# Reworked cross-partition square sums (two-stage row sums with a ones block and a transpose) and a rewritten tail for the last output block

A Trainium2 kernel in Tile, reviewed for correctness before it was run.

## The reference

~~~python
import math
import jax, jax.numpy as jnp
from jax import lax
import numpy as np
D_MODEL = 1024
BATCH = 1
SEQ = 2048
DEPTH = 1
MEM_LEN = 256
ATT_WIDTH = D_MODEL // 2
HEAD_DIM = 64
N_ATT_HEADS = ATT_WIDTH // HEAD_DIM
CONV_WIDTH = D_MODEL - ATT_WIDTH
CONV_K = 3
DILATED_PATTERNS = ((128, 1), (512, 4), (2048, 16))
N_MEM_HEADS = 4
MEM_HEAD_DIM = D_MODEL // N_MEM_HEADS
D_FF = 4 * D_MODEL
NORM_EPS = 1e-6
NEG_INF = -1e30
IN_COLS = 3 * ATT_WIDTH + 3 * CONV_WIDTH
kernel_name = "hybrid_dilated_attn_shortconv_block"
def rms_norm(x, g):
    xf = x.astype(jnp.float32)
    y = xf * lax.rsqrt(jnp.mean(xf * xf, axis=-1, keepdims=True) + NORM_EPS)
    return (y * g.astype(jnp.float32)).astype(x.dtype)
def dilated_window_attention(q, k, v, window, dilation):
    b, s, h, e = q.shape
    steps = window // dilation
    span = steps * dilation
    s_pad = -(-s // span) * span
    nb = s_pad // span
    pad = ((0, 0), (0, s_pad - s), (0, 0), (0, 0))
    def blocks(t):
        return jnp.pad(t, pad).reshape(b, nb, steps, dilation, h, e)
    def with_prev(t):
        prev = jnp.pad(t, ((0, 0), (1, 0), (0, 0), (0, 0), (0, 0), (0, 0)))[:, :-1]
        return jnp.concatenate([prev, t], axis=2)
    qb = blocks(q)
    kk = with_prev(blocks(k))
    vv = with_prev(blocks(v))
    scale = 1.0 / math.sqrt(e)
    scores = jnp.einsum('bnqrhe,bnkrhe->bnrhqk', qb, kk).astype(jnp.float32) * scale
    i = jnp.arange(steps)[:, None]
    j = jnp.arange(2 * steps)[None, :]
    band = (j >= i) & (j <= i + steps)
    has_prev = (jnp.arange(nb) > 0)[:, None, None]
    valid = band[None] & (has_prev | (j[None] >= steps))
    scores = jnp.where(valid[None, :, None, None], scores, NEG_INF)
    lse = jax.nn.logsumexp(scores, axis=-1)
    p = jnp.exp(scores - lse[..., None]).astype(v.dtype)
    o = jnp.einsum('bnrhqk,bnkrhe->bnqrhe', p, vv)
    o = o.reshape(b, s_pad, h, e)[:, :s]
    lse = jnp.transpose(lse, (0, 1, 4, 2, 3)).reshape(b, s_pad, h)[:, :s]
    return o, lse
def short_gated_conv(bg, cg, xc, conv_w):
    u = cg * xc
    up = jnp.pad(u, ((0, 0), (CONV_K - 1, 0), (0, 0)))
    s = u.shape[1]
    conv = sum(up[:, tap:tap + s] * conv_w[tap] for tap in range(CONV_K))
    return bg * conv
def hybrid_mixer(h, w_in, conv_w, g_attn_out, g_conv_out, w_out):
    b, s, _ = h.shape
    proj = h @ w_in
    q, k, v, bg, cg, xc = jnp.split(proj, 6, axis=-1)
    q = q.reshape(b, s, N_ATT_HEADS, HEAD_DIM)
    k = k.reshape(b, s, N_ATT_HEADS, HEAD_DIM)
    v = v.reshape(b, s, N_ATT_HEADS, HEAD_DIM)
    outs, lses = [], []
    for window, dilation in DILATED_PATTERNS:
        o, lse = dilated_window_attention(q, k, v, window, dilation)
        outs.append(o)
        lses.append(lse)
    mix_w = jax.nn.softmax(jnp.stack(lses, axis=0), axis=0)
    attn = jnp.einsum('pbsh,pbshe->bshe', mix_w, jnp.stack(outs, axis=0).astype(jnp.float32))
    attn = attn.astype(h.dtype).reshape(b, s, ATT_WIDTH)
    conv = short_gated_conv(bg, cg, xc, conv_w)
    merged = jnp.concatenate([rms_norm(attn, g_attn_out), rms_norm(conv, g_conv_out)], axis=-1)
    return merged @ w_out
def memory_cross_attention(h, mem_n, w_q_mem, w_kv_mem, w_o_mem):
    b, s, _ = h.shape
    q = (h @ w_q_mem).reshape(b, s, N_MEM_HEADS, MEM_HEAD_DIM)
    kv = mem_n @ w_kv_mem
    k, v = jnp.split(kv, 2, axis=-1)
    k = k.reshape(b, MEM_LEN, N_MEM_HEADS, MEM_HEAD_DIM)
    v = v.reshape(b, MEM_LEN, N_MEM_HEADS, MEM_HEAD_DIM)
    scores = jnp.einsum('bshe,bmhe->bhsm', q, k).astype(jnp.float32) / math.sqrt(MEM_HEAD_DIM)
    p = jax.nn.softmax(scores, axis=-1).astype(v.dtype)
    o = jnp.einsum('bhsm,bmhe->bshe', p, v).reshape(b, s, D_MODEL)
    return o @ w_o_mem
def squared_relu_mlp(h, w_up, w_down):
    a = jax.nn.relu(h @ w_up)
    return (a * a) @ w_down
def setup_inputs(seed: int = 0) -> dict:
    key = jax.random.key(seed)
    ks = jax.random.split(key, 17)
    f32 = jnp.float32
    def dense(k, fan_in, shape, gain=1.0):
        return jax.random.normal(k, shape, f32) * (gain * fan_in ** -0.5)
    def gain(k, n):
        return 1.0 + 0.02 * jax.random.normal(k, (n,), f32)
    return {
        "x": jax.random.normal(ks[0], (BATCH, SEQ, D_MODEL), f32),
        "mem": jax.random.normal(ks[1], (BATCH, MEM_LEN, D_MODEL), f32),
        "g_mix": gain(ks[2], D_MODEL),
        "w_in": dense(ks[3], D_MODEL, (D_MODEL, IN_COLS)),
        "conv_w": dense(ks[4], CONV_K, (CONV_K, CONV_WIDTH)),
        "g_attn_out": gain(ks[5], ATT_WIDTH),
        "g_conv_out": gain(ks[6], CONV_WIDTH),
        "w_out": dense(ks[7], D_MODEL, (D_MODEL, D_MODEL), 0.5),
        "g_xattn": gain(ks[8], D_MODEL),
        "g_mem": gain(ks[9], D_MODEL),
        "w_q_mem": dense(ks[10], D_MODEL, (D_MODEL, D_MODEL)),
        "w_kv_mem": dense(ks[11], D_MODEL, (D_MODEL, 2 * D_MODEL)),
        "w_o_mem": dense(ks[12], D_MODEL, (D_MODEL, D_MODEL), 0.5),
        "g_mlp": gain(ks[13], D_MODEL),
        "w_up": dense(ks[14], D_MODEL, (D_MODEL, D_FF)),
        "w_down": dense(ks[15], D_FF, (D_FF, D_MODEL), 0.5),
        "g_final": gain(ks[16], D_MODEL),
    }
def reference(x, mem, g_mix, w_in, conv_w, g_attn_out, g_conv_out, w_out,
              g_xattn, g_mem, w_q_mem, w_kv_mem, w_o_mem,
              g_mlp, w_up, w_down, g_final):
    for _ in range(DEPTH):
        x = x + hybrid_mixer(rms_norm(x, g_mix), w_in, conv_w, g_attn_out, g_conv_out, w_out)
        x = x + memory_cross_attention(rms_norm(x, g_xattn), rms_norm(mem, g_mem),
                                       w_q_mem, w_kv_mem, w_o_mem)
        x = x + squared_relu_mlp(rms_norm(x, g_mlp), w_up, w_down)
    return rms_norm(x, g_final)
_drawn_inputs = setup_inputs
def setup_inputs(seed=0):
    import zlib
    import numpy as np
    out = dict(_drawn_inputs(seed))
    spreads = {}
    factors = {'g_mix': 3.424,
     'g_attn_out': 8.0,
     'g_conv_out': 8.0,
     'g_xattn': 8.0,
     'g_mem': 8.0,
     'g_mlp': 4.941,
     'g_final': 2.866}
    for name, (base, spread) in spreads.items():
        noise = np.random.default_rng([zlib.crc32(name.encode()), seed]).standard_normal(out[name].shape)
        drawn = base * np.exp(spread * noise) if base else spread * noise
        out[name] = __import__('jax').numpy.asarray(drawn.astype(out[name].dtype))
    for name, factor in factors.items():
        out[name] = (out[name] * factor).astype(out[name].dtype)
    return out
~~~

## The kernel before

This version passed the check below.

Parts that the change does not touch are left out, as marked.

~~~python
import concourse.bass as bass
from concourse import mybir
F32 = mybir.dt.float32
F32R = mybir.dt.float32r
AF = mybir.ActivationFunctionType
OP = mybir.AluOpType
AX = mybir.AxisListType
PSUM = bass.MemoryType.PSUM
T, D, FF, J = 2048, 1024, 4096, 256
KC = D // 128
NTB = T // 512
HT = 1024
EPS = 1e-6
NEG = -1e30
NPAGE, NW, NS = 20, 6, 8
def f(ap):
    return ap.bitcast(F32)
class Later:
    def __init__(self):
        self.t, self.n, self.todo = 0, 0, []
    def at(self, d, fn, *args):
        self.todo.append((self.t + d, self.n, fn, args))
# ... lines 23 to 35 left out
def _body(tc, a, out):
    nc = tc.nc
    pe, dve, act, pool, sp = nc.tensor, nc.vector, nc.scalar, nc.gpsimd, nc.sync
    cp = tc.alloc_tile_pool(name="const", bufs=1)
    dp = tc.alloc_tile_pool(name="dram", bufs=1, space=bass.MemoryType.DRAM)
    mp = tc.alloc_tile_pool(name="main", bufs=1)
    pp = tc.alloc_tile_pool(name="psum", bufs=1, space=PSUM)
    lt = Later()
    later, tick = lt.at, lt.tick
    def page(shape, dt=F32):
        return mp.tile(shape, dt, name="pg", tag="pg", bufs=NPAGE)
    def w4(shape, dt=F32):
        return mp.tile(shape, dt, name="w4", tag="w4", bufs=NW)
    def s2(shape, dt=F32):
        return mp.tile(shape, dt, name="s2", tag="s2", bufs=NS)
    def bank(shape=(128, 512)):
        return pp.tile(list(shape), F32, name="ps", tag="ps", bufs=8)
    def const(name, shape):
        t = cp.tile(shape, F32, name=name)
        sp.dma_start(t, a[name])
        return t
    vd = dp.tile([3, T, 512], F32, name="vd")
    qkd = dp.tile([4, 4, 128, T], F32, name="qkd")
    bgd = dp.tile([NTB, 128, 4, 512], F32, name="bgd")
    ud = dp.tile([2, 128, 4, 512], F32, name="ud")
    cvd = dp.tile([4, 128, T], F32, name="cvd")
    atd = dp.tile([4, 128, T], F32, name="atd")
    x1d = dp.tile([KC, 128, T], F32, name="x1d")
    aqd = dp.tile([2, 2, 128, 4, 512], F32, name="aqd")
    wbd = dp.tile([2, 2, 128, 4, 512], F32, name="wbd")
    LSUM, RSUM = {1: -2, 2: -1, 3: 0, 7: 6, 11: 10}, {9: 8}
    smd = {g: {p: dp.tile([128, 4, 512], F32, name=f"smd{g + 2}_{p}") for p in ((4, 5, 6, 7) if g == 8 else (3, 5, 6, 7))} for g in (-2, -1, 0, 6, 8, 10)}
    ptd = dp.tile([2, 2, 2, 128, 4, 512], F32, name="ptd")
    x2d = dp.tile([KC, 128, T], F32, name="x2d")
    memd = dp.tile([128, KC, J], F32, name="memd")
    mzd = dp.tile([4, 2, 3, 2, T], F32, name="mzd")
    btd = dp.tile([4, 3, 2, T], F32, name="btd")
    def rsqrt(dst, src, n, width):
        tmp = cp.tile([128, 32], F32, name="tmp", bufs=2)
        ms, s, r, t = (tmp[:, i * n:(i + 1) * n] for i in range(4))
        dve.tensor_scalar(ms, src, 1.0 / width, EPS, OP.mult, OP.add)
        act.activation(s, ms, AF.Sqrt)
        dve.reciprocal(r, s)
        dve.tensor_tensor(t, r, r, OP.mult)
        dve.tensor_tensor(t, t, ms, OP.mult)
        dve.tensor_scalar(t, t, -0.5, 1.5, OP.mult, OP.add)
        dve.tensor_tensor(dst, r, t, OP.mult)
    def rows(acc):
        st = bank()
        parts = [x[:, j * 128:j * 128 + 128] for x in acc for j in range(x.shape[1] // 128)]
        n = acc[0].shape[1] // 128
        for j in range(n):
            for i in range(len(acc)):
                pe.matmul(st[:, j:j + 1], parts[i * n + j], ones, start=i == 0, stop=i == len(acc) - 1)
        return st[:, :n]
    def bcast(r):
        rb = bank()
        n = r.shape[1]
        for j in range(n):
            pe.transpose(rb[:, j * 128:j * 128 + 128], r[:, j:j + 1].to_broadcast([128, 128]), ident)
        return rb[:, :n * 128]
    def rvec():
        return cp.tile([128, 8], F32, name="rvec", bufs=4)
    class Weights:
        def __init__(self, srcs):
            self.srcs, self.raw = srcs, {}
        def load(self, i):
            if i >= len(self.srcs) or i in self.raw:
                return
            i -= i % 2
            t = page([128, 2, KC, 128])
            for j in range(2):
                self.raw[i + j] = t[:, j]
                sp.dma_start(t[:, j], self.srcs[i + j].rearrange("p (k c) -> p k c", k=KC))
        def get(self, i):
            for d in range(7):
                self.load(i + d)
            return self.raw[i]
    order = (1, 2, 6, 7, 4, 5, 3)
    QUAD = [(0, 0), (0, 1), (1, 0), (1, 1)]
    DST = {1: (0, 0), 2: (0, 0), 6: (0, 1), 7: (1, 1), 4: (1, 0), 5: (1, 1), 3: (0, 1)}
    DONE = (2, 4, 5, 3)
    KIND = dict(enumerate(["vg", "ux", "qk"] * 2 + [None] * 2 + ["w", "w", "s", "s", "o", "o"] + ["up", "down"] * 8, -2))
    NS_ = len(KIND) - 2
    KEEP = {g: kd in ("ux", "qk", "up") or g == 1 for g, kd in KIND.items()}
    BQ = {g: {} for g in KIND}
    WQ, WP, OP_, S2_, TS, C = {}, {}, {}, {}, {}, {}
    LOOK = 4
    WHOLE = {(-2, 1), (-2, 2), (0, 2), (6, 2), (6, 4), (19, 4)}
    bk, pss, OUT = {}, {}, {}
    WSUM = ({3: (-1, 5), 2: (-1, 5), 1: (14, 16), 4: (18, 20)}, {3: (-1, 3), 2: (0, 4), 1: (10, 14), 4: (18, 20)})
    OSUM = ({3: (0, 2), 2: (0, 2), 4: (6, 8), 1: (10, 12)}, {3: (6, 8), 4: (11, 12), 1: (15, 16)})
# ... lines 128 to 288 left out
    for g in KIND:
        if KIND[g]:
            for fn, tab in ((w_sum, WSUM[KEEP[g]] if g not in LSUM else {}), (o_sum, OSUM[KEEP[g]] if g not in RSUM else {})):
                for i, ds in tab.items():
                    for m, d in enumerate(ds):
                        if g == 6 and i in (2, 3):
                            d = (2, 5)[m] if fn is w_sum else (3, 4)[m]
                        if fn is o_sum and i == 4 and not KEEP[g] and (g, 2) in WHOLE:
                            d += 3
                        if g == -2 and i in (2, 3):
                            d = (5 if fn is w_sum else 4) + m
                        if g == -2 and fn is o_sum and i == 4:
                            d = 8 + 2 * m
                        put(28 * g + d, fn, g, i, m)
        if KIND[g] and g + 1 < NS_ and KIND[g + 1]:
            if g + 1 in LSUM:
                for i, p in enumerate(order):
                    after(28 * g + 18 + 4 * i, s_load, g + 1, p)
            else:
                for d, q in ((13, (0, 0)), (19, (1, 1)), (21, (1, 0)), (22, (0, 1))):
                    after(28 * g + d, w_load, g + 1, *q)
    def ahead(n):
        for fn, *args in plan.pop(n, ()):
            fn(*args)
    def behind(n):
        for fn, *args in post.pop(n, ()):
            fn(*args)
    def done(n):
        g, r = divmod(n, 28)
        OUT[KIND[g]](g, order[r // 4], r % 4, pss.pop(n))
    def step(n, prev=True):
        if prev:
            done(n - 1)
        ahead(n)
        pss[n] = mlp_mm(n)
        behind(n)
        tick()
    def mlp_mm(n, cols=slice(0, 512), mid=None):
        r = n % 28
        p, m = order[r // 4], r % 4
        if cols.start == 0:
            if p in (1, 2, 5):
                bk[p, m] = bank()
        ps = bk[{6: 1, 7: 1, 4: 1, 3: 5}.get(p, p), m][:, cols]
        if (n // 28, p) in WHOLE:
            return whole_mm(n, p, m, ps)
        wt, o = WP[n], OP_[n // 4]
        if KIND[n // 28] == "vg" and m > 1:
            for t in range(2):
                ts = slice((2 * m - 4 + t) * 128, (2 * m - 3 + t) * 128)
                for k in range(4):
                    for j, (l, x) in enumerate(((0, 0), (0, 1), (1, 0))):
                        pe.matmul(ps[:, t * 256:t * 256 + 256], o[x][:, k, ts], wt[l][:, k],
                                  start=t == k == j == 0 and p in (1, 2, 5), stop=k == 3 and j == 2, skip_group_check=True)
            return ps
        for k in range(4):
            for j, (l, x) in enumerate(((0, 0), (0, 1), (1, 0))):
                pe.matmul(ps, wt[l][:, m % 2, k * 128:k * 128 + 128], o[x][:, k, cols], start=k == 0 and j == 0 and p in (1, 2, 5),
                          stop=k == 3 and j == 2, skip_group_check=True)
            if mid and k == 1:
                mid()
        return ps
    def whole_mm(n, p, m, ps):
        g, x = n // 28, OP_[n // 4]
        first = p in (1, 2, 5)
        for t in range(2 if g == -2 and m > 1 else 1):
            for k in range(4):
                if g == -2 and m > 1:
                    b = 2 * m - 4 + t
                    pe.matmul(ps[:, t * 256:t * 256 + 256].rearrange("p (j c) -> p j c", j=2), x[:, k, b * 128:b * 128 + 128],
                              WQ[g, 0, p - 1][:, 2:4, k * 128:k * 128 + 128],
                              start=t == k == 0, stop=k == 3, skip_group_check=True)
                else:
                    pe.matmul(ps, w_src2(g, p, m // 2 * 2)[:, m % 2, k * 128:k * 128 + 128], x[:, k] if g == -2 else x[k],
                              start=first and k == 0, stop=k == 3, skip_group_check=True)
        return ps
    def half(hf, j):
        return slice(hf * HT + j * 512, hf * HT + j * 512 + 512)
    acc_ = {}
    def square(key, y):
        sq = s2([128, 2, 512])
        act.activation(sq, y, AF.Square)
        if key not in acc_:
            acc_[key] = sq
        else:
            later(1, dve.tensor_tensor, acc_[key], acc_[key], sq, OP.add)
    def sums(key):
        return rows([acc_[key][:, i] for i in range(2)])
    def dma(dst, src):
        sp.dma_start(dst, src)
    XH = [{}, {}]
    BQ.update({-1: XH[0], 0: XH[0], 1: XH[1], 2: XH[1], 3: XH[1]})
    XR, rx, rbx = BQ[-2], {}, {}
    def h_load(to, hf, i, j):
        to[i, j] = page([128, 4, 512])
        sp.dma_start(to[i, j], a["xT"][:, 4 * i:4 * i + 4, half(hf, j)])
    WQ[-2, 0, 0] = page([128, 4, 512])
    XR[0, 0] = page([128, 4, 512])
    g_mix = cp.tile([128, KC], F32, name="g_mix")
# ... lines 388 to 390 left out
        if k == 0:
            sp.dma_start(g_mix, a["g_mix"])
    for m in range(1, 4):
        sp.dma_start(WQ[-2, 0, 0][:, m], a["w_in"][m, :, :512])
    ones = cp.tile([128, 1], F32, name="ones")
    dve.memset(ones, 1.0)
    dummy = cp.tile([128, 1], F32, name="dummy")
    act.activation(dummy, ones, AF.Sqrt)
    WQ[-2, 0, 1] = page([128, 4, 512])
    sp.dma_start(WQ[-2, 0, 1][:, 0], a["w_in"][0, :, 512:])
    h_load(XR, 0, 1, 0)
    for m in range(1, 4):
        sp.dma_start(WQ[-2, 0, 1][:, m], a["w_in"][m, :, 512:])
# ... lines 404 to 407 left out
    for m in range(4):
        sp.dma_start(WQ[-2, 1, 1][:, m], a["w_in"][4 + m, :, 512:])
    ident = const("ident", [128, 128])
    g_ac = const("g_ac", [128, KC])
    g_x = const("g_xattn", [128, KC])
    g_mem = const("g_mem", [128, KC])
    g_mlp = const("g_mlp", [128, KC])
    g_fin = const("g_final", [128, KC])
    cw = const("conv_w", [128, 4, 3])
    r1 = cp.tile([128, 16], F32, name="r1")
    r1s = cp.tile([128, 16], F32, name="r1s")
    ss2 = cp.tile([128, 16], F32, name="ss2")
    rc = cp.tile([128, 16], F32, name="rc")
    X01 = XR[0, 1]
    def x_half():
        XR[0, 1] = page([128, 4, 512])
        for k in range(4):
            act.activation(XR[0, 1][:, k], X01[:, k], AF.Copy, scale=g_mix[:, k:k + 1])
    def h_sq(hf, i, j, k):
        x = XH[1][i, j] if hf else X01 if (i, j) == (0, 1) else XR[i, j]
        square(("x", hf, j), x[:, 2 * k:2 * k + 2])
    def h_rows(hf, j):
        st = sums(("x", hf, j))
        rx[hf, j] = rvec()
# ... lines 432 to 444 left out
    def store_v(b, i, vs):
        a_, rr = divmod(b, 4)
        cs = slice(i * 256, i * 256 + 256)
        sp.dma_start(vd[2, b * 128:b * 128 + 128, cs], vs)
        sp.dma_start(vd[1].rearrange("(n rr a u) c -> rr a n u c", n=4, rr=4, a=4)[rr, a_][:, :, cs], vs)
        sp.dma_start(vd[0].rearrange("(n r u) c -> r n u c", n=16, r=16)[b][:, :, cs], vs)
    def vg_out(g, p, m, ps):
        i, j = DST[p]
        if (g, i, j) not in C:
            C[g, i, j] = page([128, 4, 512])
        c = C[g, i, j][:, m]
        if p in (1, 6, 7, 4):
            act.activation(c, ps, AF.Copy)
        else:
            dve.tensor_tensor(c, ps, c, OP.add)
        if p in DONE:
            later(9 if g < 0 and p == 2 else 1, vg_done, g, i, j, m)
    def vg_done(g, i, j, m):
        hf = (g + 2) // 3
        c = C[g, i, j]
        if m < 2:
            if m == 1:
                if hf == 0:
                    dve.tensor_tensor(c[:, 0:2], c[:, 0:2], rbx[0, j].unsqueeze(1).to_broadcast([128, 2, 512]), OP.mult)
                later(1, dma, bgd[2 * hf + j, :, 2 * i:2 * i + 2], c[:, 0:2])
            return
        for t in range(2):
            b = 2 * m - 4 + t
            vs = c[:, m, t * 256:t * 256 + 256]
            if hf == 0:
                act.activation(vs, vs, AF.Copy, scale=rx[0, j][:, b:b + 1])
            later(1, store_v, hf * 8 + j * 4 + b, i, vs)
    for i, j, d in ((0, 0, 2), (1, 0, 6), (1, 1, 8), (0, 1, 10)):
        for k in range(2):
            after(V0 + d + k, h_sq, 0, i, j, k)
    for d, fn, j in ((10, h_rows, 0), (13, h_rb, 0), (13, h_rows, 1), (16, h_rb, 1)):
        after(V0 + d, fn, 0, j)
    for hf, n, q in ((0, V0, {(0, 0): 12, (1, 0): 16, (1, 1): 19, (0, 1): 21}),
                     (1, 0, {(0, 0): 5, (1, 0): 7, (1, 1): 15, (0, 1): 17})):
        for (i, j), d in q.items():
            after(n + d, h_load, XH[hf], hf, i, j)
        for i, j, ds in ((0, 0, (17, 18, 19, 20)), (1, 0, (21, 22, 23, 24)), (1, 1, (26, 26, 27, 27)), (0, 1, (28, 28, 29, 30))):
            for k in range(4):
                after(n + ds[k], h_scale, hf, i, j, k)
        for k in range(2):
            after(n + 30 + 2 * k, h_sum, hf, k)
    for i, j, d in ((0, 0, 8), (1, 0, 10), (1, 1, 18), (0, 1, 20)):
        for k in range(2):
            after(d + k, h_sq, 1, i, j, k)
    for d, fn, j in ((14, h_rows, 0), (16, h_rb, 0), (23, h_rows, 1), (25, h_rb, 1)):
        after(d, fn, 1, j)
    U, BG, CY = {}, {}, {}
    def ux_out(g, p, m, ps):
        hf = (g + 1) // 3
        i, j = DST[p]
        if i == 0 or j:
            if (g, i, j) not in C:
                C[g, i, j] = page([128, 4, 512])
            c = C[g, i, j][:, m]
        if p in (1, 6, 7):
            act.activation(c, ps, AF.Copy)
        elif p == 4:
            c = C[g, 0, 0][:, m]
            dve.tensor_tensor(c, ps, c, OP.mult)
        else:
            dve.tensor_tensor(c, ps, c, OP.add)
            if p == 3 and m % 2:
                c = C[g, 0, 1][:, m - 1:m + 1]
                dve.tensor_tensor(c, c, C[g, 1, 1][:, m - 1:m + 1], OP.mult)
        if p in (4, 3) and m == 3:
            U[hf, j] = C[g, 0, j]
            if hf == 0:
                later(1, dma, ud[j], U[hf, j])
    def qk_split(g, i, j, m, src):
        n = src.shape[1] if len(src.shape) == 3 else 1
        if m % 2 == 0:
            bk["k"] = page([128, 2, 2, 512], F32R)
        hi, lo = (bk["k"][:, :, l] if n == 2 else bk["k"][:, m % 2, l] for l in range(2))
        act.activation(hi, src, AF.Copy)
        later(1, dve.tensor_tensor, lo, src, f(hi), OP.subtract)
        for m_ in range(m, m + n):
            for l in range(2):
                later(1 + l, dma, qkd[m_, 2 * i + l, :, half(g // 3, j)], f(bk["k"][:, m_ % 2, l]))
    def qk_out(g, p, m, ps):
        i, j = DST[p]
# ... lines 530 to 537 left out
        else:
            dve.tensor_tensor(c, ps, c, OP.add)
            if m % 2:
                qk_split(g, i, j, m - 1, C[g, i, j][:, m - 1:m + 1])
# ... lines 542 to 548 left out
    def u_edge():
        U["e"] = [None] * 4
        t_ = s2([128, 4, 2, 128])
        dve.memset(t_[:, :, :, 0:1], 0.0)
        for c in range(4):
            dve.tensor_copy(t_[:, c, :, 1:128], U[1, 1][:, c].rearrange("p (r u) -> p r u", u=128)[:, 2:4, 0:127])
            U["e"][c] = t_[:, c].rearrange("p r u -> p (r u)")
    def conv(hf, j, c):
        tb = 2 * hf + j
# ... lines 558 to 560 left out
        before = U[(tb - 1) // 2, (tb - 1) % 2][:, c] if tb else U["e"][c]
        act.activation(y, u, AF.Copy, scale=cw[:, c, 2:3])
        for i in (1, 0):
            later(2 - i, conv_tap, y, u, before[:, before.shape[1] - 256 + 128 * i:], cw[:, c, i:i + 1])
        if c % 2:
            y = CY[tb][:, c - 1:c + 1]
            later(2, dve.tensor_tensor, y, y, BG[hf, j][:, c - 1:c + 1], OP.mult)
            later(3, square, ("c", tb), y)
        if c == 3:
            later(3, dma, cvd[:, :, half(hf, j)].rearrange("c p t -> p c t"), CY[tb])
            later(9, conv_rows, tb)
    def conv_tap(y, u, before, w):
        n = before.shape[1]
        dve.scalar_tensor_tensor(y[:, n:], u[:, :512 - n], w, y[:, n:], op0=OP.mult, op1=OP.add)
        dve.scalar_tensor_tensor(y[:, :n], before, w, y[:, :n], op0=OP.mult, op1=OP.add)
    def conv_rows(tb):
        rsqrt(rc[:, tb * 4:tb * 4 + 4], sums(("c", tb)), 4, 512)
    for n, fn, *args in ((57, u_load, 0), (57, u_load, 1), (58, bg_load, 0, 1), (80, bg_load, 1, 0), (95, bg_load, 1, 1),
                         (111, u_edge), (106, u_load, 0), (108, bg_load, 0, 0)):
        after(n, fn, *args)
    for (hf, j), ds in {(0, 1): (60, 63, 66, 70), (1, 0): (85, 88, 91, 94), (1, 1): (103, 105, 107, 109),
                        (0, 0): (117, 118, 119, 121)}.items():
        for c in range(4):
            after(ds[c], conv, hf, j, c)
    mem = {}
    def mem_load(src):
        mem["x"] = page([128, KC, J])
        sp.dma_start(mem["x"], src)
    def mk(k):
        return mem["x"][:, k]
    def mem_sum(k):
        square("mem", mem["x"][:, 4 * k:4 * k + 4].rearrange("p (a b) c -> p a (b c)", a=2))
    def mem_rows():
        st = rows([acc_["mem"][:, i // 2, i % 2 * J:i % 2 * J + J] for i in range(4)])
        mem["r"] = rvec()
        rsqrt(mem["r"][:, :2], st, 2, D)
    def mem_scale(k):
        if k == 0:
            mem["rb"] = bcast(mem["r"][:, :2])
        dve.scalar_tensor_tensor(mk(k), mk(k), g_mem[:, k:k + 1], mem["rb"], op0=OP.mult, op1=OP.mult)
        if k == 7:
            later(2, dma, memd, mem["x"])
    WS2 = Weights([a["w_kv"][i] for i in range(8)] + [a["w_qT"][i] for i in range(8)])
    for n, fn, *args in ((32, mem_load, a["memT"]), (40, mem_rows), (94, mem_load, memd),
                         (98, WS2.load, 0), (106, WS2.load, 2), (109, WS2.load, 4)):
        after(n, fn, *args)
    for k in range(2):
        after(34 + 2 * k, mem_sum, k)
    for k in range(KC):
        after(41 + k, mem_scale, k)
    for n in range(V0 - 4, V0):
        ahead(n)
    for n in range(V0, 4 * 28):
        step(n, n > V0)
    done(4 * 28 - 1)
    K, QT, VT = {}, {}, {}
    def load_q(pr):
        for h in range(2):
            QT[pr, 2, h] = t_ = page([128, T], F32R)
            for l in range(2):
                sp.dma_start(f(t_[l * 64:l * 64 + 64]), qkd[pr, l, h * 64:h * 64 + 64])
    def order_q(pr, pat, b):
        h, b = divmod(b, 4)
        if b == 0:
            QT[pr, pat, h] = page([128, T], F32R)
        src, to = f(QT[pr, 2, h])[:, b * 512:b * 512 + 512], QT[pr, pat, h]
        if pat:
            to = to.rearrange("p (n rr a u) -> p a rr n u", n=4, rr=4, a=4)[:, b]
            pool.tensor_copy(to, src.rearrange("p (rr n u) -> p rr n u", rr=4, n=4))
        else:
            to = to.rearrange("p (n b r u) -> p b r n u", n=16, b=4, r=4)[:, b]
            src = src.rearrange("p (r n u) -> p r n u", r=4, n=16)
            if b % 2:
                act.activation(to, src, AF.Copy)
            else:
                dve.tensor_copy(to, src)
    def load_k(pr, h, i):
        K[pr, h, i] = t_ = page([128, T], F32R)
# ... lines 639 to 653 left out
    QO = (0, 2, 4, 6, 8, 9, 11, 13)
    def halves(t_, pat):
        if pat == 1:
            return t_.rearrange("p (a h u) -> p h a u", a=4, h=2)
        return t_.rearrange("p (r h u) -> p h r u", r=16, h=2)
    def first(pat, b):
        return pat == 2 or (pat == 1 and b < 4) or (pat == 0 and b == 0)
    def qk(i):
        pr, pat, b = units[i]
        if pat == 2 and b == 0:
            stat[pr] = cp.tile([128, 2, 96], F32, name="stat", bufs=2)
# ... lines 665 to 677 left out
        S = bank()
        SP = s2([128, 2, 512])
# ... lines 680 to 739 left out
    def pv(i):
# ... lines 741 to 747 left out
        V = VT[pr, pat]
# ... lines 749 to 802 left out
    def comb_tb(pr, tb, eng, bts):
        ts = slice(tb * 512, tb * 512 + 512)
        N = [NT[pr, i] for i in range(3)]
# ... lines 806 to 850 left out
    def y_sum(i, tb):
# ... lines 852 to 855 left out
        else:
# ... lines 857 to 859 left out
            later(1, dve.tensor_tensor, acc_["y_", i, tb], acc_["y_", i, tb], sq, OP.add)
    def y_rows(i, tb):
        d = yb[i, tb]
        st = sums(("y_", i, tb))
# ... lines 864 to 876 left out
    A = {}
# ... lines 878 to 925 left out
    WS = Weights([a["w_kv"][i] for i in range(8, 16)] + [a["w_o"][i] for i in range(8)])
# ... lines 927 to 945 left out
    R = {}
    def r_load(g, i, j):
        R[g, i, j] = page([128, 4, 512])
        ts = half(g % 2, j)
        sp.dma_start(R[g, i, j], a["xT"][:, 4 * i:4 * i + 4, ts] if g < 8 else
                     x1d[4 * i:4 * i + 4, :, ts].rearrange("k p t -> p k t"))
    def x1_rows(tb, key):
        st = sums(key)
        rsqrt(r1[:, tb * 4:tb * 4 + 4], st, 4, D)
        dve.tensor_scalar(r1s[:, tb * 4:tb * 4 + 4], r1[:, tb * 4:tb * 4 + 4], -1.0 / 16, None, OP.mult)
        dve.tensor_scalar(r1[:, tb * 4:tb * 4 + 4], r1[:, tb * 4:tb * 4 + 4], 1.0 / 16, None, OP.mult)
    def x2_rows(tb, key):
        dve.tensor_copy(ss2[:, tb * 4:tb * 4 + 4], sums(key))
    def res_out(g, p, m, ps):
        t = g % 2
        i, j = DST[p]
        y = R[g, i, j][:, m]
        dve.tensor_tensor(y, ps, y, OP.add)
        if p in DONE:
            if m % 2:
                square((g, j), R[g, i, j][:, m - 1:m + 1])
            if m == 3:
                later(1, dma, (x1d if g < 8 else x2d)[4 * i:4 * i + 4, :, half(t, j)].rearrange("k p t -> p k t"), R[g, i, j])
            if (p, m) in ((4, 3), (3, 3)):
                later(6, x1_rows if g < 8 else x2_rows, 2 * t + j, (g, j))
    PT = {}
    def b_load(g, i, j):
        BQ[g][i, j] = page([128, 4, 512])
        sp.dma_start(BQ[g][i, j], aqd[i, j] if g < 10 else ptd[g - 10, i, j])
    def soft_out(g, p, m, ps):
        i, j = DST[p]
        if (g, i, j) not in C:
            C[g, i, j] = page([128, 4, 512])
        P = C[g, i, j][:, m]
        if p in (1, 6, 7):
            act.activation(P, ps, AF.Copy)
            return
        c = g % 2 * 8 + i * 4 + m
        sm = cp.tile([128, 8], F32, name="small", bufs=6)
        P2, ps2 = (t_.rearrange("p (h j) -> p h j", h=2) for t_ in (P, ps))
        if p == 4:
            dve.tensor_reduce(sm[:, 0:2], ps2, op=OP.max, axis=AX.X)
        else:
            for h in range(2):
                dve.tensor_tensor_reduce(P2[:, h], ps2[:, h], P2[:, h], 1.0, -3e38, OP.add, OP.max, sm[:, h:h + 1])
        dve.tensor_scalar(sm[:, 2:4], sm[:, 0:2], r1s[:, c:c + 1], None, OP.mult)
        for h in range(2):
            act.activation(P2[:, h], (ps2 if p == 4 else P2)[:, h], AF.Exp, bias=sm[:, 2 + h:3 + h], scale=r1[:, c:c + 1],
                           accum_out=sm[:, 4 + h:5 + h])
        later(1, soft_norm, P2, sm)
        later(3, soft_t, g, i, j, m, P)
    def soft_norm(P2, sm):
        dve.reciprocal(sm[:, 6:8], sm[:, 4:6])
        for h in range(2):
            dve.tensor_scalar(P2[:, h], P2[:, h], sm[:, 6 + h:7 + h], None, OP.mult)
    def soft_t(g, i, j, m, P):
        pt = bank((128, 4, 128))
        for k in range(4):
            pe.transpose(pt[:, k], P[:, k * 128:k * 128 + 128], ident)
# ... lines 1005 to 1009 left out
    X, Y = [{}, {}], {}
    ssr = {}
    FIN = 14
# ... lines 1013 to 1020 left out
    def x_scale(hf, j, k):
        x = X[hf][k // 4, j][:, k % 4]
        dve.scalar_tensor_tensor(x, x, g_mlp[:, k:k + 1], ssr["rb", hf, j], op0=OP.mult, op1=OP.mult)
    def x_sum(hf, k):
        b11, b12, b21, b22 = (X[hf][i, j][:, 2 * k:2 * k + 2] for i, j in QUAD)
        dve.tensor_tensor(b12, b22, b12, OP.subtract)
        dve.tensor_tensor(b12, b11, b12, OP.add)
    def y_in(hf, i, j):
        Y[hf, i, j] = page([128, 4, 512])
        sp.dma_start(Y[hf, i, j], x2d[4 * i:4 * i + 4, :, half(hf, j)].rearrange("k p t -> p k t"))
    def up_out(g, p, m, ps):
        i, j = DST[p]
        if (g, i, j) not in C:
            BQ[g + 1][i, j] = C[g, i, j] = page([128, 4, 512])
        c = C[g, i, j][:, m]
        if p in (1, 6, 7):
            act.activation(c, ps, AF.Copy)
            return
        if p == 4:
            act.activation(c, ps, AF.Relu)
        else:
            dve.tensor_tensor(c, ps, c, OP.add)
            act.activation(c, c, AF.Relu)
        act.activation(c, c, AF.Square)
    def fin_rows(hf, j):
        st = sums(("y", hf, j))
        ssr["f", hf, j] = rvec()
        rsqrt(ssr["f", hf, j][:, :4], st, 4, D)
    def fin_rb(hf, j):
        ssr["fb", hf, j] = bcast(ssr["f", hf, j][:, :4])
    def fin_m(hf, j, k):
        y = Y[hf, k // 4, j][:, k % 4]
        dve.scalar_tensor_tensor(y, y, g_fin[:, k:k + 1], ssr["fb", hf, j], op0=OP.mult, op1=OP.mult)
        if k % 4 == 3:
            sp.dma_start(out[k - 3:k + 1, :, half(hf, j)].rearrange("k p t -> p k t"), Y[hf, k // 4, j])
    def final(hf, j):
        later(1 if hf else 4, fin_rows, hf, j)
        d = 2 if hf else FIN
        later(d, fin_rb, hf, j)
        for k in range(KC):
            later(d + 1 + (k // 2 if hf else k), fin_m, hf, j, k)
    def down_out(g, p, m, ps):
        q, hf = (g - 12) // 2 % 4, (g - 12) // 8
        i, j = DST[p]
        y = Y[hf, i, j][:, m]
        dve.tensor_tensor(y, ps, y, OP.add)
        if q == 3 and p in DONE:
            ys = [m]
            if hf and j and p == 3 and m == 2:
                sq = s2([128, 512])
                act.activation(sq, y, AF.Square)
                bk["sq"] = sq
            else:
                ys = (m - 1, m) if m % 2 else ()
                if ys:
                    square(("y", hf, j), Y[hf, i, j][:, m - 1:m + 1])
            if (p, m) in ((4, 3), (3, 3)):
                later(1, final, hf, j)
            if hf == 1 and j == 1:
                for m_ in ys:
                    y = Y[hf, i, j][:, m_]
                    act.activation(y, y, AF.Copy, scale=g_fin[:, 4 * i + m_:4 * i + m_ + 1])
    for g in (6, 7, 10, 11):
        after(28 * g - (6 if g % 2 else 1), r_load, g, 0, 0)
        for d, q in ((2, (0, 1)), (4, (1, 1)), (6, (1, 0))):
# ... lines 1086 to 1088 left out
    for i, tb, d in ((1, 2, 8), (1, 3, 10), (0, 2, 12), (0, 3, 13)):
        after(W0 + d, y_load, i, tb)
        after(W0 + d, y_put, i, tb)
        d = {(1, 2): 15, (1, 3): 22, (0, 2): 19, (0, 3): 24}[i, tb]
        if i == 0:
            after(W0 + d - 5, y_sum, i, tb)
            after(W0 + d - 3, y_rows, i, tb)
        after(W0 + d - 1, y_rb, i, tb)
        for k in range(4):
            after(W0 + d + k, y_k, i, tb, k)
    for g in range(8, 12):
        if g in RSUM:
            for i, p in enumerate(order):
                after(28 * g - 10 + 4 * i, t_load, g, p)
        else:
            for d, q in ((19, (0, 0)), (20, (1, 0)), (22, (1, 1)), (23, (0, 1))):
                after(28 * (g - 1) + d, b_load, g, *q)
    XLD = {(0, 0): 4, (1, 0): 6, (1, 1): 12, (0, 1): 13}
    XSC = {(0, 0): (11, 12, 13, 15), (1, 0): (20, 21, 22, 23), (1, 1): (21, 22, 23, 24), (0, 1): (27, 28, 29, 30)}
# ... lines 1108 to 1124 left out
    B = {}
    V5 = page([128, KC, J])
    def fold_o(t):
        h, e = divmod(t, 2)
        if e == 0:
            bk["f"] = [[bank() for nh in range(2)] for jb in range(2)]
        if h % 2 == 0 and e == 1:
            for i in range(2):
                B[i, h // 2] = page([128, 4, 512])
        w = WS.get(8 + t)
        for jb in range(2):
            jl = slice(jb * 128, jb * 128 + 128)
            for nh in range(2):
                ns = slice(nh * 4, nh * 4 + 4)
                ps = bk["f"][jb][nh]
                pe.matmul(ps, V5[:, t, jl], w[:, ns], start=e == 0, stop=e == 1)
                if e:
                    k = h % 2 * 2 + jb
                    to = B[nh, h // 2].rearrange("p m (k c) -> p m k c", k=4)[:, :, k]
                    src = ps.rearrange("p (m c) -> p m c", m=4)
                    if nh:
                        dve.tensor_copy(to, src)
                    else:
                        act.activation(to, src, AF.Copy)
        if e and h % 2:
            for i in range(2):
                later(1 if h == 1 else 3 + i, dma, wbd[i, h // 2], B[i, h // 2])
    for t in range(16):
        n = W0 + t - 16
        if t in (3, 5):
            w_load(6, 1, int(t == 5))
        if t in (1, 3):
            y_scale(1, t // 2, 1, 1)
        if t == 7:
            for i, tb in ((0, 0), (0, 1)):
                y_load(i, tb)
            for i, tb in ((1, 0), (1, 1), (0, 0), (0, 1)):
                y_put(i, tb)
            for tb in range(2):
                later(5 + 3 * tb, y_sum, 0, tb)
                later(7 + 3 * tb, y_rows, 0, tb)
                y_scale(0, tb, 9 + 3 * tb)
        ahead(n)
        if t < 8:
            mem_proj(t, WS.get(t), V5)
        else:
            fold_o(t - 8)
        behind(n)
        tick()
    for n in range(W0, NS_ * 28 - 1):
        step(n, n > W0)
    n = NS_ * 28 - 1
    done(n - 1)
    ahead(n)
    lt.flush()
    rv, sq = ([mk_() for _ in range(2)] for mk_ in (rvec, lambda: s2([128, 256])))
    rbp = [None] * 2
    def last_mm(h, mid=None):
        cs = slice(h * 256, h * 256 + 256)
        y = Y[1, 0, 1][:, 3, cs]
        dve.tensor_tensor(y, mlp_mm(n, cs, mid), y, OP.add)
        act.activation(sq[h], y, AF.Square)
    def last_rows(h):
        acc = acc_["y", 1, 1]
        st = bk["st", h] = bank()
        for i in range(2):
            for j in range(2):
                c = 2 * h + j
                pe.matmul(st[:, j:j + 1], acc[:, i, c * 128:c * 128 + 128], ones, start=i == j == 0, stop=False,
                          skip_group_check=True)
    def last_rs(h):
        st = bk["st", h]
        for j in range(2):
            pe.matmul(st[:, j:j + 1], sq[h][:, j * 128:j * 128 + 128], ones, start=False, stop=j == 1, skip_group_check=True)
        rsqrt(rv[h][:, :2], st[:, :2], 2, D)
    def last_rb(h):
        rbp[h] = bcast(rv[h][:, :2])
    def last_out(h, *work):
        cs = slice(h * 256, h * 256 + 256)
        hs = slice(HT + 512 + h * 256, HT + 768 + h * 256)
        for (i, j), q in work:
            ys = Y[1, i, 1][:, 2 * j:2 * j + 2, cs]
            if (i, j) == (0, 1):
                y = Y[1, 0, 1][:, 3, cs]
                dve.tensor_tensor(Y[1, 0, 1][:, 2, cs], Y[1, 0, 1][:, 2, cs], rbp[h], OP.mult)
                dve.scalar_tensor_tensor(y, y, g_fin[:, 3:4], rbp[h], op0=OP.mult, op1=OP.mult)
            else:
                dve.tensor_tensor(ys, ys, rbp[h].unsqueeze(1).to_broadcast([128, 2, 256]), OP.mult)
            k = 4 * i + 2 * j
            q.dma_start(out[k:k + 2, :, hs].rearrange("k p t -> p k t"), ys)
    last_mm(0)
    acc = acc_["y", 1, 1][:, 0]
    dve.tensor_tensor(acc, acc, bk["sq"], OP.add)
    last_mm(1, lambda: last_rows(0))
    last_rs(0)
    last_rows(1)
    last_rb(0)
    last_rs(1)
    last_out(0, ((0, 0), sp), ((1, 0), sp))
    last_rb(1)
    last_out(0, ((1, 1), sp), ((0, 1), sp))
    last_out(1, ((0, 0), sp), ((1, 1), act), ((0, 1), sp), ((1, 0), act))
    lt.flush()
    pp.release()
    mp.release()
    dp.release()
    cp.release()
def _layouts(inp):
    import numpy as np
# ... lines 1234 to 1237 left out
    def feat(m):
        return np.ascontiguousarray(m.reshape(-1, 128, m.shape[1]).transpose(1, 0, 2))
    def mtiles(w):
        k, m = w.shape
        return np.ascontiguousarray(w.reshape(k // 128, 128, m // 128, 128).transpose(2, 1, 0, 3)
                                    .reshape(m // 128, 128, k))
    def col(g):
        return np.ascontiguousarray(g.reshape(-1, 128).T)
    o["xT"] = feat(n["x"][0].T[:, perm])
    o["memT"] = feat(n["mem"][0].T)
    w = n["w_in"]
    t = mtiles(w)
# ... lines 1250 to 1277 left out
def kernel(**inputs):
# ... lines 1279 to 1284 left out
    aps = {n: nc.dram_tensor(n, v.shape, mybir.dt.from_np(v.dtype), kind="ExternalInput").ap()
           for n, v in arrays.items()}
    out = nc.dram_tensor("out_0_dram", (KC, 128, T), F32, kind="ExternalOutput").ap()
# ... lines 1288 to 1295 left out
~~~

## The change

The square sums behind every RMS norm used tiny matmuls with the squares as stationary operand. The new form keeps a 32-column block of ones stationary and streams the squares, putting each 128-token chunk in its own PSUM quadrant. One step later a transpose turns those rows back into per-token columns, so the tensor engine need not wait for the copy in between. The tail gives the last product one bank per 256-column half, computes the final rsqrt in row form and broadcasts it with selector matmuls. For the second half, `g_fin` is folded into `Y` ahead of the final scaling.

~~~diff
--- before.py
+++ after.py
@@ -79,16 +79,22 @@
         dve.tensor_tensor(t, r, r, OP.mult)
         dve.tensor_tensor(t, t, ms, OP.mult)
         dve.tensor_scalar(t, t, -0.5, 1.5, OP.mult, OP.add)
         dve.tensor_tensor(dst, r, t, OP.mult)
-    def rows(acc):
+    def rows_a(acc):
         st = bank()
-        parts = [x[:, j * 128:j * 128 + 128] for x in acc for j in range(x.shape[1] // 128)]
         n = acc[0].shape[1] // 128
-        for j in range(n):
-            for i in range(len(acc)):
-                pe.matmul(st[:, j:j + 1], parts[i * n + j], ones, start=i == 0, stop=i == len(acc) - 1)
-        return st[:, :n]
+        for i, x in enumerate(acc):
+            for j in range(n):
+                pe.matmul(st[j * 32:j * 32 + 32, :128], ones32, x[:, j * 128:j * 128 + 128], start=i == 0,
+                          stop=i == len(acc) - 1, skip_group_check=True)
+        rt = cp.tile([128, 128], F32, name="rowt", bufs=2)[:n * 32]
+        act.activation(rt, st[:n * 32, :128], AF.Copy)
+        return st, rt, n
+    def rows_b(st, rt, n):
+        to = st[:, 128:128 + n * 32]
+        pe.transpose(to, rt, ident[:n * 32, :n * 32])
+        return to.rearrange("p (j r) -> p j r", r=32)[:, :, 0]
     def bcast(r):
         rb = bank()
         n = r.shape[1]
         for j in range(n):
@@ -322,15 +328,22 @@
         ahead(n)
         pss[n] = mlp_mm(n)
         behind(n)
         tick()
-    def mlp_mm(n, cols=slice(0, 512), mid=None):
+    def mlp_mm(n, cols=slice(0, 512)):
         r = n % 28
         p, m = order[r // 4], r % 4
-        if cols.start == 0:
-            if p in (1, 2, 5):
-                bk[p, m] = bank()
-        ps = bk[{6: 1, 7: 1, 4: 1, 3: 5}.get(p, p), m][:, cols]
+        if p in (1, 2, 5) and not (n >= (NS_ - 1) * 28 + 20 and m == 3):
+            bk[p, m] = bank()
+        if n >= (NS_ - 1) * 28 + 20 and m == 3 and cols.stop - cols.start == 512:
+            return [mlp_mm(n, slice(h * 256, h * 256 + 256)) for h in range(2)]
+        if n >= (NS_ - 1) * 28 + 20 and m == 3:
+            h = cols.start // 256
+            if p == 5:
+                bk[p, m, h] = bank()
+            ps = bk[5, m, h][:, :256]
+        else:
+            ps = bk[{6: 1, 7: 1, 4: 1, 3: 5}.get(p, p), m][:, cols]
         if (n // 28, p) in WHOLE:
             return whole_mm(n, p, m, ps)
         wt, o = WP[n], OP_[n // 4]
         if KIND[n // 28] == "vg" and m > 1:
@@ -344,10 +357,8 @@
         for k in range(4):
             for j, (l, x) in enumerate(((0, 0), (0, 1), (1, 0))):
                 pe.matmul(ps, wt[l][:, m % 2, k * 128:k * 128 + 128], o[x][:, k, cols], start=k == 0 and j == 0 and p in (1, 2, 5),
                           stop=k == 3 and j == 2, skip_group_check=True)
-            if mid and k == 1:
-                mid()
         return ps
     def whole_mm(n, p, m, ps):
         g, x = n // 28, OP_[n // 4]
         first = p in (1, 2, 5)
@@ -371,10 +382,13 @@
         if key not in acc_:
             acc_[key] = sq
         else:
             later(1, dve.tensor_tensor, acc_[key], acc_[key], sq, OP.add)
+    part_ = {}
+    def sums_a(key):
+        part_[key] = rows_a([acc_[key][:, i] for i in range(2)])
     def sums(key):
-        return rows([acc_[key][:, i] for i in range(2)])
+        return rows_b(*part_.pop(key))
     def dma(dst, src):
         sp.dma_start(dst, src)
     XH = [{}, {}]
     BQ.update({-1: XH[0], 0: XH[0], 1: XH[1], 2: XH[1], 3: XH[1]})
@@ -393,8 +407,10 @@
     for m in range(1, 4):
         sp.dma_start(WQ[-2, 0, 0][:, m], a["w_in"][m, :, :512])
     ones = cp.tile([128, 1], F32, name="ones")
     dve.memset(ones, 1.0)
+    ones32 = cp.tile([128, 32], F32, name="ones32")
+    dve.memset(ones32, 1.0)
     dummy = cp.tile([128, 1], F32, name="dummy")
     act.activation(dummy, ones, AF.Sqrt)
     WQ[-2, 0, 1] = page([128, 4, 512])
     sp.dma_start(WQ[-2, 0, 1][:, 0], a["w_in"][0, :, 512:])
@@ -477,8 +493,10 @@
     for i, j, d in ((0, 0, 2), (1, 0, 6), (1, 1, 8), (0, 1, 10)):
         for k in range(2):
             after(V0 + d + k, h_sq, 0, i, j, k)
     for d, fn, j in ((10, h_rows, 0), (13, h_rb, 0), (13, h_rows, 1), (16, h_rb, 1)):
+        if fn is h_rows:
+            after(V0 + d - 1, sums_a, ("x", 0, j))
         after(V0 + d, fn, 0, j)
     for hf, n, q in ((0, V0, {(0, 0): 12, (1, 0): 16, (1, 1): 19, (0, 1): 21}),
                      (1, 0, {(0, 0): 5, (1, 0): 7, (1, 1): 15, (0, 1): 17})):
         for (i, j), d in q.items():
@@ -491,8 +509,10 @@
     for i, j, d in ((0, 0, 8), (1, 0, 10), (1, 1, 18), (0, 1, 20)):
         for k in range(2):
             after(d + k, h_sq, 1, i, j, k)
     for d, fn, j in ((14, h_rows, 0), (16, h_rb, 0), (23, h_rows, 1), (25, h_rb, 1)):
+        if fn is h_rows:
+            after(d - 1, sums_a, ("x", 1, j))
         after(d, fn, 1, j)
     U, BG, CY = {}, {}, {}
     def ux_out(g, p, m, ps):
         hf = (g + 1) // 3
@@ -567,8 +587,9 @@
             later(2, dve.tensor_tensor, y, y, BG[hf, j][:, c - 1:c + 1], OP.mult)
             later(3, square, ("c", tb), y)
         if c == 3:
             later(3, dma, cvd[:, :, half(hf, j)].rearrange("c p t -> p c t"), CY[tb])
+            later(8, sums_a, ("c", tb))
             later(9, conv_rows, tb)
     def conv_tap(y, u, before, w):
         n = before.shape[1]
         dve.scalar_tensor_tensor(y[:, n:], u[:, :512 - n], w, y[:, n:], op0=OP.mult, op1=OP.add)
@@ -589,10 +610,12 @@
     def mk(k):
         return mem["x"][:, k]
     def mem_sum(k):
         square("mem", mem["x"][:, 4 * k:4 * k + 4].rearrange("p (a b) c -> p a (b c)", a=2))
+    def mem_rows_a():
+        part_["mem"] = rows_a([acc_["mem"][:, i // 2, i % 2 * J:i % 2 * J + J] for i in range(4)])
     def mem_rows():
-        st = rows([acc_["mem"][:, i // 2, i % 2 * J:i % 2 * J + J] for i in range(4)])
+        st = rows_b(*part_.pop("mem"))
         mem["r"] = rvec()
         rsqrt(mem["r"][:, :2], st, 2, D)
     def mem_scale(k):
         if k == 0:
@@ -600,9 +623,9 @@
         dve.scalar_tensor_tensor(mk(k), mk(k), g_mem[:, k:k + 1], mem["rb"], op0=OP.mult, op1=OP.mult)
         if k == 7:
             later(2, dma, memd, mem["x"])
     WS2 = Weights([a["w_kv"][i] for i in range(8)] + [a["w_qT"][i] for i in range(8)])
-    for n, fn, *args in ((32, mem_load, a["memT"]), (40, mem_rows), (94, mem_load, memd),
+    for n, fn, *args in ((32, mem_load, a["memT"]), (39, mem_rows_a), (40, mem_rows), (94, mem_load, memd),
                          (98, WS2.load, 0), (106, WS2.load, 2), (109, WS2.load, 4)):
         after(n, fn, *args)
     for k in range(2):
         after(34 + 2 * k, mem_sum, k)
@@ -966,8 +989,9 @@
                 square((g, j), R[g, i, j][:, m - 1:m + 1])
             if m == 3:
                 later(1, dma, (x1d if g < 8 else x2d)[4 * i:4 * i + 4, :, half(t, j)].rearrange("k p t -> p k t"), R[g, i, j])
             if (p, m) in ((4, 3), (3, 3)):
+                later(5, sums_a, (g, j))
                 later(6, x1_rows if g < 8 else x2_rows, 2 * t + j, (g, j))
     PT = {}
     def b_load(g, i, j):
         BQ[g][i, j] = page([128, 4, 512])
@@ -1048,36 +1072,48 @@
         rsqrt(ssr["f", hf, j][:, :4], st, 4, D)
     def fin_rb(hf, j):
         ssr["fb", hf, j] = bcast(ssr["f", hf, j][:, :4])
     def fin_m(hf, j, k):
-        y = Y[hf, k // 4, j][:, k % 4]
-        dve.scalar_tensor_tensor(y, y, g_fin[:, k:k + 1], ssr["fb", hf, j], op0=OP.mult, op1=OP.mult)
+        y, rb = Y[hf, k // 4, j][:, k % 4], ssr["fb", hf, j]
+        if hf:
+            y = Y[hf, k // 4, j][:, k % 4:k % 4 + 2]
+            dve.tensor_tensor(y, y, rb.unsqueeze(1).to_broadcast([128, 2, 512]), OP.mult)
+            k += 1
+        else:
+            dve.scalar_tensor_tensor(y, y, g_fin[:, k:k + 1], rb, op0=OP.mult, op1=OP.mult)
         if k % 4 == 3:
             sp.dma_start(out[k - 3:k + 1, :, half(hf, j)].rearrange("k p t -> p k t"), Y[hf, k // 4, j])
     def final(hf, j):
-        later(1 if hf else 4, fin_rows, hf, j)
-        d = 2 if hf else FIN
+        later(1 if hf else 3, sums_a, ("y", hf, j))
+        later(2 if hf else 4, fin_rows, hf, j)
+        d = 3 if hf else FIN
         later(d, fin_rb, hf, j)
-        for k in range(KC):
+        for k in range(0, KC, 2) if hf else range(KC):
             later(d + 1 + (k // 2 if hf else k), fin_m, hf, j, k)
     def down_out(g, p, m, ps):
         q, hf = (g - 12) // 2 % 4, (g - 12) // 8
         i, j = DST[p]
         y = Y[hf, i, j][:, m]
-        dve.tensor_tensor(y, ps, y, OP.add)
+        if type(ps) is list:
+            for h, x in enumerate(ps):
+                yh = y[:, h * 256:h * 256 + 256]
+                dve.tensor_tensor(yh, x, yh, OP.add)
+        else:
+            dve.tensor_tensor(y, ps, y, OP.add)
         if q == 3 and p in DONE:
-            ys = [m]
-            if hf and j and p == 3 and m == 2:
-                sq = s2([128, 512])
-                act.activation(sq, y, AF.Square)
-                bk["sq"] = sq
-            else:
-                ys = (m - 1, m) if m % 2 else ()
+            end = hf and j and p == 3
+            ys = (m - 1, m) if m % 2 else ()
+            if end:
+                ys = (m - 1, m) if m == 1 else (m,) if m == 2 else ()
                 if ys:
-                    square(("y", hf, j), Y[hf, i, j][:, m - 1:m + 1])
+                    sq = s2([128, len(ys), 512])
+                    act.activation(sq, Y[hf, i, j][:, ys[0]:m + 1], AF.Square)
+                    bk["sq"] = bk.get("sq", []) + [sq[:, x] for x in range(len(ys))]
+            elif ys:
+                square(("y", hf, j), Y[hf, i, j][:, m - 1:m + 1])
             if (p, m) in ((4, 3), (3, 3)):
                 later(1, final, hf, j)
-            if hf == 1 and j == 1:
+            if hf == 1:
                 for m_ in ys:
                     y = Y[hf, i, j][:, m_]
                     act.activation(y, y, AF.Copy, scale=g_fin[:, 4 * i + m_:4 * i + m_ + 1])
     for g in (6, 7, 10, 11):
@@ -1091,8 +1127,9 @@
         after(W0 + d, y_put, i, tb)
         d = {(1, 2): 15, (1, 3): 22, (0, 2): 19, (0, 3): 24}[i, tb]
         if i == 0:
             after(W0 + d - 5, y_sum, i, tb)
+            after(W0 + d - 4, sums_a, ("y_", i, tb))
             after(W0 + d - 3, y_rows, i, tb)
         after(W0 + d - 1, y_rb, i, tb)
         for k in range(4):
             after(W0 + d + k, y_k, i, tb, k)
@@ -1161,9 +1198,10 @@
             for i, tb in ((1, 0), (1, 1), (0, 0), (0, 1)):
                 y_put(i, tb)
             for tb in range(2):
                 later(5 + 3 * tb, y_sum, 0, tb)
-                later(7 + 3 * tb, y_rows, 0, tb)
+                later(7 + 3 * tb, sums_a, ("y_", 0, tb))
+                later(8 + 3 * tb, y_rows, 0, tb)
                 y_scale(0, tb, 9 + 3 * tb)
         ahead(n)
         if t < 8:
             mem_proj(t, WS.get(t), V5)
@@ -1176,55 +1214,52 @@
     n = NS_ * 28 - 1
     done(n - 1)
     ahead(n)
     lt.flush()
-    rv, sq = ([mk_() for _ in range(2)] for mk_ in (rvec, lambda: s2([128, 256])))
-    rbp = [None] * 2
-    def last_mm(h, mid=None):
+    st = bank()
+    sel = s2([128, 4, 128])
+    dve.memset(sel, 0.0)
+    for c in range(4):
+        dve.memset(sel[c * 32:c * 32 + 1, c], 1.0)
+    def last_rows(x, c0, first, last):
+        for c in range(x.shape[1] // 128):
+            r = (c0 + c) * 32
+            pe.matmul(st[r:r + 32, :128], ones32, x[:, c * 128:c * 128 + 128], start=first, stop=last, skip_group_check=True)
+    last = []
+    for h in range(2):
         cs = slice(h * 256, h * 256 + 256)
         y = Y[1, 0, 1][:, 3, cs]
-        dve.tensor_tensor(y, mlp_mm(n, cs, mid), y, OP.add)
-        act.activation(sq[h], y, AF.Square)
-    def last_rows(h):
-        acc = acc_["y", 1, 1]
-        st = bk["st", h] = bank()
-        for i in range(2):
-            for j in range(2):
-                c = 2 * h + j
-                pe.matmul(st[:, j:j + 1], acc[:, i, c * 128:c * 128 + 128], ones, start=i == j == 0, stop=False,
-                          skip_group_check=True)
-    def last_rs(h):
-        st = bk["st", h]
-        for j in range(2):
-            pe.matmul(st[:, j:j + 1], sq[h][:, j * 128:j * 128 + 128], ones, start=False, stop=j == 1, skip_group_check=True)
-        rsqrt(rv[h][:, :2], st[:, :2], 2, D)
-    def last_rb(h):
-        rbp[h] = bcast(rv[h][:, :2])
-    def last_out(h, *work):
+        dve.tensor_tensor(y, mlp_mm(n, cs), y, OP.add)
+        sq = s2([128, 256])
+        act.activation(sq, y, AF.Square)
+        last.append(sq)
+    early = [acc_["y", 1, 1][:, x] for x in range(2)] + bk["sq"]
+    for k, x in enumerate(early):
+        last_rows(x, 0, k == 0, False)
+    for h in range(2):
+        last_rows(last[h], 2 * h, False, True)
+    y = Y[1, 0, 1][:, 3]
+    act.activation(y, y, AF.Copy, scale=g_fin[:, 3:4])
+    rw = cp.tile([128, 5, 128], F32, name="rw")
+    ms, s_, r_, t_, ro = (rw[:, x] for x in range(5))
+    dve.tensor_scalar(ms, st[:, :128], 1.0 / D, EPS, OP.mult, OP.add)
+    act.activation(s_, ms, AF.Sqrt)
+    dve.reciprocal(r_, s_)
+    dve.tensor_tensor(t_, r_, r_, OP.mult)
+    dve.tensor_tensor(t_, t_, ms, OP.mult)
+    dve.tensor_scalar(t_, t_, -0.5, 1.5, OP.mult, OP.add)
+    dve.tensor_tensor(ro, r_, t_, OP.mult)
+    rb = [bank() for h in range(2)]
+    for c in range(4):
+        pe.matmul(rb[c // 2][:, c % 2 * 128:c % 2 * 128 + 128], sel[:, c], ro, start=True, stop=True)
+    for h in range(2):
         cs = slice(h * 256, h * 256 + 256)
         hs = slice(HT + 512 + h * 256, HT + 768 + h * 256)
-        for (i, j), q in work:
+        for w, (i, j) in enumerate(QUAD):
             ys = Y[1, i, 1][:, 2 * j:2 * j + 2, cs]
-            if (i, j) == (0, 1):
-                y = Y[1, 0, 1][:, 3, cs]
-                dve.tensor_tensor(Y[1, 0, 1][:, 2, cs], Y[1, 0, 1][:, 2, cs], rbp[h], OP.mult)
-                dve.scalar_tensor_tensor(y, y, g_fin[:, 3:4], rbp[h], op0=OP.mult, op1=OP.mult)
-            else:
-                dve.tensor_tensor(ys, ys, rbp[h].unsqueeze(1).to_broadcast([128, 2, 256]), OP.mult)
+            dve.tensor_tensor(ys, ys, rb[h][:, :256].unsqueeze(1).to_broadcast([128, 2, 256]), OP.mult)
             k = 4 * i + 2 * j
-            q.dma_start(out[k:k + 2, :, hs].rearrange("k p t -> p k t"), ys)
-    last_mm(0)
-    acc = acc_["y", 1, 1][:, 0]
-    dve.tensor_tensor(acc, acc, bk["sq"], OP.add)
-    last_mm(1, lambda: last_rows(0))
-    last_rs(0)
-    last_rows(1)
-    last_rb(0)
-    last_rs(1)
-    last_out(0, ((0, 0), sp), ((1, 0), sp))
-    last_rb(1)
-    last_out(0, ((1, 1), sp), ((0, 1), sp))
-    last_out(1, ((0, 0), sp), ((1, 1), act), ((0, 1), sp), ((1, 0), act))
+            (act if h and w % 2 else sp).dma_start(out[k:k + 2, :, hs].rearrange("k p t -> p k t"), ys)
     lt.flush()
     pp.release()
     mp.release()
     dp.release()
~~~

## The check

The check is the build for the chip, then a run in the instruction-level simulator with its race detector on. The run must end, and the outputs must be finite and agree with the reference within bounds. The ways it can end:

A. it passes
B. a data race: two accesses to the same memory (SBUF, PSUM or DRAM) that nothing orders, a PSUM bank conflict among them
C. a semaphore race: a wait that different increments can meet, or an increment or clear that is not ordered with a wait and can change what the wait sees
D. deadlock or hang: instructions wait on each other for ever, whether the build finds the cycle, the simulator stops, or the run times out
E. NaN or inf turns up in an output or on the way
F. wrong values: finite, but they differ from the reference by more than the check allows
G. a read of memory that was never written or still holds another tile's data, or an access out of bounds
H. the build refuses the kernel: no space, an operand or instruction that the hardware rules do not allow, or a check of the builder such as low-precision accumulation
I. the chip stops the program with an error

## The review, before the run

**SBUF space (least trusted).** Pages take 20 × 8 KiB = 160 KiB and `s2` takes 8 × 4 KiB = 32 KiB. The six `w4` slots are unseen, but `wt[l][:, m % 2, ...]` suggests 4 KiB each, or 24 KiB, giving 216 KiB. The Trainium skill's SBUF page gives 224 KiB active, less any descriptor scratch. The change adds `ones32` (128 B), `rowt` (2 × 512 B) and `rw` (2560 B), about 3.7 KB. The visible constants already take about 3.2 KB. That leaves roughly 1.3 KB for hidden constants such as masks. It fits only if those are small and the scratch is nearly gone.

**Accumulation bits.** `rows_a` runs all `j` with `start=i == 0`, then the later `i`. Chunk `j` writes partitions 32j to 32j+31 only. By the skill's PSUM page, a start clears the bank only on the written quadrants, so the four open groups do not disturb each other. The transpose goes to columns 128 and up, after `rt` has been copied out.

**Output at partition 96.** `st[96:128, :128]` with M=32 is a column tile. The skill's TensorE page lists 0/32/64/96 as starts. A small builder risk remains.

**Order of the deferred add and `sums_a`.** `square` defers its add with `later(1, ...)`.
- `h_sq(1, 0, 1, 1)` runs at step 21 and `sums_a` now runs at 22; before, the read was at 23. V0+11 to V0+12 and `y_sum` at d-5 to `sums_a` at d-4 have the same gap.
- If `tick` advances the time before running due work, the add lands at the end of step 21 and the order holds. If it runs first and advances after, the sum misses one add. `tick` is not shown; in the lines printed, every delay is at least 1, which suits the first reading.
- In the `later` chain, the `y_sum` at 5 puts its add at 6, and `sums_a` at 7 follows it. Conv adds at 4 and sums at 8. `res_out` adds at 1 and sums at 5. The memory sum has steps to spare.

**Every `sums` has its `sums_a`.** `h_rows`, `conv_rows`, `y_rows` (both routes), `x1_rows`, `x2_rows` and `fin_rows` are all paired with equal keys. `mem_rows` has `mem_rows_a`.

**PSUM slots (8).** `st` now lives one step longer.
- In the MLP the peak is at most four product banks, one p=2 bank, `st` and up to two broadcast banks, which is 8.
- At the end there are `bk[5,0..2]`, two half banks and the `fb` bank: 6. Adding the final `st` makes 7, and the older ones are dead before the two `rb` banks.
- The last two conv sums fall around steps 117 and 129, where bank use is hidden. This is a small deadlock risk.

**`rowt` and `s2` slots.** The `rowt` windows are one step long and do not pile up past two. At the tail `s2` holds `acc_`, two `bk["sq"]` tiles, `sel` and two `last` tiles: 6 of 8.

**Split last product.** For n ≥ 776 and m = 3, p=5 opens `bk[5,3,h]` with its own start. p=3 accumulates into it with start false. `down_out` handles the list, and the last n goes through the explicit loop with 256-column slices.

**Tail sum.** `acc_["y",1,1]` covers four feature blocks, `bk["sq"]` covers three and `last` covers one: eight in all. Start comes only at k=0 per quadrant; stop comes in `last`. All 128 rows of `st` are written, so `ro` is finite.

**Selector.** `sel[c*32, c, :] = 1`, so the matmul yields `ro[32c, n]` on every partition. `sel` is fully zeroed first.

**`g_fin`.** For hf=1 every finished block is squared and then scaled: p=2, 4 and 5 by pairs, p=3 at m=1 and m=2, and m=3 in the tail. `fin_m` for hf=1 then multiplies by `rb` only, in pairs, and stores at k=3 and k=7. Nothing is scaled twice or missed.

**Numerics.** The sums stay in fp32, and the selector multiplies by 1 and 0.

Chances: A 60, B 2, C 1, D 6, E 1, F 9, G 2, H 18, I 1.

Forecast: A

## The result

The version passed the check. It also gave the right result on a Trainium2 chip.

## Why

The version passed the check and was right on a chip. No partial runs are shown, so the mechanisms below come from reading the code.

**Four open groups in one bank.** `rows_a` opens a group per 128-token chunk with `start=i == 0`, and only then adds the later `i`. All four share one bank and the same columns. This holds because `st[j * 32:j * 32 + 32, :128]` gives each chunk one whole 32-partition quadrant. The Trainium skill's PSUM page says that a start clears the written-bits of the bank only on the quadrants it writes. Sixteen rows per chunk would put two chunks in one quadrant, where the same page says that groups on different partitions are not independent: a start clears the bank's bits, and any matmul write sets the bits of its columns, across the whole quadrant.

**Same bank for the transpose.** `to = st[:, 128:128 + n * 32]` lies beside the sums. The sums have already been copied by `act.activation(rt, st[:n * 32, :128], AF.Copy)`, and the transpose reads `rt`, so the copy comes first. Taking `[:, :, 0]` of each group of 32 columns returns one value per token and chunk.

**Sums taken one step earlier.** The smallest gap is one step, as with `h_sq(1, 0, 1, 1)`, registered at step 21, with `sums_a` at 22. `square` defers its add by `later(1, ...)`. The order holds if `tick` advances time before it runs due work. In the other order the read would come before that add and miss two of eight feature blocks. That is about a quarter of the sum, making the inverse root about 15% too large. The pass fits the first reading, but the body of `tick` is not shown.

**The split last product.** `NS_` is 28, so the condition starts at n = 776. It takes effect at n = 779 (p=5, m=3) and n = 783 (p=3, m=3). At 779 each half gets its own `bk[p, m, h] = bank()` and its own start. `down_out` reads both halves through the list branch. At 783 `ps = bk[5, m, h][:, :256]` accumulates on with start false, after that read. Had p=3 opened new banks, the earlier partial product would have been lost.

**Eight blocks in the final sum.** `acc_["y", 1, 1]` now holds only the p=5 blocks, which are four. `bk["sq"]` holds p=3 blocks 0, 1 and 2, and `last` holds block 3. Leaving m=1 in `square` as well would have counted two blocks twice.

**Finite rows under the selector.** `sel` is zero except at partitions 0, 32, 64 and 96, yet the matmul reads all 128 rows of `ro`. The 32 columns of `ones32` fill every row of `st` with a real sum. With a single ones column the other rows would be unwritten: the simulator would refuse the read of an earlier tile's bytes there, and zero times NaN is NaN.

**`g_fin` once per block.** For `hf == 1`, `down_out` scales each finished block after it is squared. The tail scales block 3 after both `Square` calls. `fin_m` and the tail then multiply by the row factor only.

**Space and banks.** The build accepted about 3.7 KB of new SBUF per partition and found no deadlock over the eight PSUM slots, although `st` now lives a step longer. The margins are not settled, since some tiles and the attention section are left out.

## On a chip

A simulator pass leaves open whether the silicon clears written-bits per quadrant as modelled; the skill's PSUM page reports that as measured on trn2. The chip run shown gave the right result for this kernel. Nothing shown tells its speed or how it behaves over repeated runs.

## The review in hindsight

The forecast was right. The deciding step was "Chunk `j` writes partitions 32j to 32j+31 only", tied to the rule that a start clears only the written quadrants. The count of "eight in all" feature blocks and the remark that "All 128 rows of `st` are written, so `ro` is finite" closed the tail.

The step on `tick` was left conditional, which was fair. Its supporting remark, "every delay is at least 1, which suits the first reading", is weak: a delay of 1 works under either order.

The space worry carried 18 for H. Its total of 216 KiB rested on a guessed `w4` tile size. The firmer ground was that the earlier version fitted, so only the roughly 3.7 KB of growth was in question.

## What to carry to other kernels

When several accumulation groups are open at once in a PSUM bank, check that each group owns whole 32-partition quadrants, or, within one quadrant, that only the first matmul there carries a start and that the groups use disjoint columns, or (trn2 only) that the region was memset to 0 first and no matmul there carries a start. When a sum is read a step earlier, list every deferred add and compare its step with the new read. When a selector matmul picks rows by zeros and ones, check that every row it reads has been written and is finite.
